# A change to a kernel

A Trainium2 kernel in raw Bass. Each change is traced through the code before it is run; then its result is given, and at the end why.

## The inputs

From the reference program:

~~~python
D_MODEL = 1024
BATCH = 1
SEQ = 2048
DEPTH = 1
D_MIX = D_MODEL
D_LRU = D_MIX // 2
LRU_HEADS = 8
LRU_HEAD_DIM = D_LRU // LRU_HEADS
LRU_CONV = 4
LRU_C = 8.0
D_POOL = D_MIX - D_LRU
POOL_WINDOWS = (2, 4, 8, 16)
POOL_GROUPS = len(POOL_WINDOWS)
POOL_GROUP_DIM = D_POOL // POOL_GROUPS
D_IN = 2 * D_LRU + D_POOL
D_FF = 3 * D_MODEL
FFN_CONV = 3
D_PLE = 256
EPS = 1e-6
kernel_name = 'hybrid_rglru_pool_block'
_drawn_inputs = setup_inputs
def setup_inputs(seed: int = 0) -> dict:
    key = jax.random.key(seed)
    ks = jax.random.split(key, 26)
    f32 = jnp.float32
    def nrm(k, shape, fan_in):
        return jax.random.normal(k, shape, f32) * (fan_in ** -0.5)
    def gain(k, shape):
        return 1.0 + 0.05 * jax.random.normal(k, shape, f32)
    def small(k, shape):
        return 0.02 * jax.random.normal(k, shape, f32)
    a_target = jax.random.uniform(ks[9], (DEPTH, D_LRU), f32, 0.9, 0.999)
    base = a_target ** (1.0 / LRU_C)
    lam = jnp.log(base) - jnp.log1p(-base)
    return {
        'x': jax.random.normal(ks[0], (BATCH, SEQ, D_MODEL), f32),
        'p': jax.random.normal(ks[1], (DEPTH, BATCH, SEQ, D_PLE), f32),
        'g_mix': gain(ks[2], (DEPTH, D_MODEL)),
        'w_in': nrm(ks[3], (DEPTH, D_MODEL, D_IN), D_MODEL),
        'w_conv_lru': nrm(ks[4], (DEPTH, LRU_CONV, D_LRU), LRU_CONV),
        'b_conv_lru': small(ks[5], (DEPTH, D_LRU)),
        'w_a': nrm(ks[6], (DEPTH, LRU_HEADS, LRU_HEAD_DIM, LRU_HEAD_DIM), LRU_HEAD_DIM),
        'b_a': small(ks[7], (DEPTH, D_LRU)),
        'w_x': nrm(ks[8], (DEPTH, LRU_HEADS, LRU_HEAD_DIM, LRU_HEAD_DIM), LRU_HEAD_DIM),
        'b_x': small(ks[10], (DEPTH, D_LRU)),
        'lam': lam,
        'w_pool': nrm(ks[11], (DEPTH, POOL_GROUPS, POOL_GROUP_DIM, POOL_GROUP_DIM), POOL_GROUP_DIM),
        'b_pool': small(ks[12], (DEPTH, D_POOL)),
        'pool_scale': gain(ks[13], (DEPTH, D_POOL)),
        'w_out': nrm(ks[14], (DEPTH, D_MIX, D_MODEL), D_MIX),
        'g_ffn': gain(ks[15], (DEPTH, D_MODEL)),
        'w_up': nrm(ks[16], (DEPTH, D_MODEL, 2 * D_FF), D_MODEL),
        'w_conv_ffn': nrm(ks[17], (DEPTH, FFN_CONV, 2 * D_FF), FFN_CONV),
        'b_conv_ffn': small(ks[18], (DEPTH, 2 * D_FF)),
        'w_down': nrm(ks[19], (DEPTH, D_FF, D_MODEL), D_FF),
        'g_ple': gain(ks[20], (DEPTH, D_MODEL)),
        'w_ple_gate': nrm(ks[21], (DEPTH, D_MODEL, D_MODEL), D_MODEL),
        'b_ple_gate': small(ks[22], (DEPTH, D_MODEL)),
        'w_ple_proj': nrm(ks[23], (DEPTH, D_PLE, D_MODEL), D_PLE),
        'g_final': gain(ks[24], (D_MODEL,)),
    }
def setup_inputs(seed=0):
    import zlib
    import numpy as np
    out = dict(_drawn_inputs(seed))
    spreads = {}
    factors = {'b_a': 36.713,
     'b_x': 28.019,
     'b_pool': 4.837,
     'b_conv_ffn': 4.577,
     'g_ple': 8.0,
     'b_ple_gate': 47.963}
    for name, (base, spread) in spreads.items():
        noise = np.random.default_rng([zlib.crc32(name.encode()), seed]).standard_normal(out[name].shape)
        drawn = base * np.exp(spread * noise) if base else spread * noise
        out[name] = __import__('jax').numpy.asarray(drawn.astype(out[name].dtype))
    for name, factor in factors.items():
        out[name] = (out[name] * factor).astype(out[name].dtype)
    return out
~~~

## The kernel

This version passes the check below. Parts that the changes do not touch are left out, as marked.

~~~python
from contextlib import ExitStack, contextmanager
import concourse.bass as bass
from concourse import mybir
F32 = mybir.dt.float32
F32R = mybir.dt.float32r
ALU = mybir.AluOpType
ACT = mybir.ActivationFunctionType
P = 128
SEQ, D = 2048, 1024
BLOCK = 1024
BLOCKS = SEQ // BLOCK
BANK = 512
HALVES = BLOCK // BANK
DT = D // P
GROUPS = 4
WINDOWS = (2, 4, 8, 16)
HALO_POOL = 16
LRU_TAPS, FFN_TAPS = 4, 3
HALO_LRU, HALO_FFN = LRU_TAPS - 1, FFN_TAPS - 1
LRU_C = 8.0
EPS = 1e-6
FF = 3 * D
PLE_TILES = 2
CHUNK = 8
CHUNKS = FF // P // CHUNK
KP = 4
PANEL = KP * P
RING = 4
WIDE = BLOCK + HALO_POOL
def plan():
    jobs, panels, ends = {}, {}, []
    used = 0
    def job(name, n_panels):
        nonlocal used
        jobs[name] = len(ends)
# ... lines 36 to 53 stand in the diff
    for c in range(CHUNKS):
        for j in range(CHUNK):
            job(("gate", c, j), 2)
# ... lines 57 to 65 stand in the diff
JOBS, PANELS, ENDS = plan()
NJ, NP = len(ENDS), ENDS[-1]
CJ, CP = 3 * CHUNK, 6 * CHUNK
# ... lines 69 to 71 left out
def _cols():
    at = 0
    for name, n in (("g_mix", DT), ("g_ffn", DT), ("g_ple", DT), ("g_final", DT), ("w_lru", LRU_TAPS * GROUPS),
                    ("b_lru", GROUPS), ("b_a", GROUPS), ("b_x", GROUPS), ("lam", GROUPS), ("b_pool", GROUPS),
                    ("pool_scale", GROUPS), ("b_gate", DT), ("ffn", CHUNKS * CHUNK * 2 * (FFN_TAPS + 1))):
        COLS[name] = at
        at += n
# ... lines 79 to 84 stand in the diff
        self.base, self.k = 0, 0
    def mark(self, ins):
        ins.then_inc(self.sem, 1)
        self.k += 1
        return self.base + self.k
    def link(self, ins):
        self.eng.wait_ge(self.sem, self.mark(ins))
# ... lines 92 to 102 left out
def build(nc, xT, pT, wpan, par_d, outT):
    with ExitStack() as ctx:
        def sb(name, shape, dt=F32):
            return ctx.enter_context(nc.sbuf_tensor(name, shape, dt))
        def sem(name):
            return ctx.enter_context(nc.semaphore(name))
# ... lines 109 to 115 stand in the diff
        AG = sb("AG", [P, WIDE])
        AV = sb("AV", [P, WIDE])
        RS = sb("RS", [P, BLOCK])
        raw = [sb(f"raw{i}", [P, PANEL]) for i in range(RING)]
        whi = [sb(f"whi{i}", [P, PANEL], F32R) for i in range(RING)]
        wlo = [sb(f"wlo{i}", [P, PANEL], F32R) for i in range(RING)]
# ... lines 122 to 129 left out
        state = sb("state", [P, GROUPS])
        means = sb("means", [P, P])
        eps_t = sb("eps_t", [P, 1])
        decay = sb("decay", [P, GROUPS])
        ndecay = sb("ndecay", [P, GROUPS])
# ... lines 135 to 142 stand in the diff
        p_in = sem("p_in")
        panel_in = [sem(f"panel_in{i}") for i in range(RING)]
        panel_hi, panel_lo = sem("panel_hi"), sem("panel_lo")
        jobs_done = sem("jobs_done")
        slot_free = [sem(f"slot_free{i}") for i in range(RING)]
# ... lines 148 to 158 stand in the diff
        g_sum, v_sum, g_conv, g_act = sem("g_sum"), sem("v_sum"), sem("g_conv"), sem("g_act")
        f_raw, f_hi, f_ready = sem("f_raw"), sem("f_hi"), sem("f_ready")
        p_hi, p_ready = sem("p_hi"), sem("p_ready")
        sg_ready, h_done = sem("sg_ready"), sem("h_done")
        out_ready = sem("out_ready")
        out_written = [sem(f"out_written{i}") for i in range(4)]
        dve_chain, act_chain = sem("dve_chain"), sem("act_chain")
        sp_dve, sp_act = sem("sp_dve"), sem("sp_act")
        def col(name, i):
            return par[:, COLS[name] + i:COLS[name] + i + 1]
# ... lines 169 to 171 left out
        def job_count(b, j):
            return b * NJ + j + 1
        def free_count(b, j):
            return b * (NJ // RING) + j // RING + 1
        x_tiles = xT.rearrange("(k p) (b t) -> b p k t", p=P, t=BLOCK)
        p_tiles = pT.rearrange("(k p) (b t) -> b p k t", p=P, t=BLOCK)
        out_tiles = outT.rearrange("(k p) (b t) -> b p k t", p=P, t=BLOCK)
        panel_groups = wpan.rearrange("(g s) p c -> g s p c", s=RING)
        GROUPS_OF_PANELS = NP // RING
# ... lines 181 to 189 stand in the diff
                    sync.wait_ge(panel_lo, (b * GROUPS_OF_PANELS + g) * RING + (s + 1 - RING))
# ... lines 191 to 219 stand in the diff
                sync.wait_ge(out_written[q], BLOCKS * 16 + 16)
        @block.gpsimd
        def _(pool):
            for q in range(4):
                pool.sem_inc(out_written[q], 16)
        @block.tensor
        def _(pe):
# ... lines 227 to 242 left out
            def projection(b, j, n, rhs, tiles, ready=None, at=0, block_jobs=None, block_panels=None):
                pe.wait_ge(slot_free[j % RING], (b * (NJ // RING) if block_jobs is None else block_jobs) + j // RING + 1)
                bp = b * NP if block_panels is None else block_panels
                for i in range(0, tiles, KP):
                    mm = panel_products(bp, n + i // KP, j, rhs, i, min(KP, tiles - i),
                                        i == 0, i + KP >= tiles, ready)
                mm.then_inc(jobs_done, 1)
# ... lines 250 to 313 stand in the diff
        def _(act):
            def split(b, first, last, after=None, base=None):
                bp, bg, bj = base or (b * NP, b * (NP // RING), b * NJ)
                if after is not None and last > first:
                    act.wait_ge(jobs_done, bj + after + 1)
                for n in range(first, last):
                    act.wait_ge(panel_in[n % RING], (bg + n // RING) * 16 + 16)
# ... lines 321 to 361 stand in the diff
                    act.wait_ge(jobs_done, job_count(b, jx))
                    nc.scalar.activation(I, slot[jx % RING][:], ACT.Sigmoid, bias=col("b_x", m)
                                         ).then_inc(slot_free[jx % RING], 1)
# ... lines 365 to 400 stand in the diff
                    pairs = b * (CHUNKS * CHUNK) + c * CHUNK
                    at = c * CHUNK_PAR + COLS["ffn"]
                    nc.scalar.copy(cpar_act[:], par[:, bass.ds(at, CHUNK_PAR)]).then_inc(act_chain, 1)
                    act.wait_ge(act_chain, b * CHUNKS + c + 1)
                    for j in range(CHUNK):
                        refill(b, JOBS[("gate", 0, j)], base)
                        act.wait_ge(ug_ready, pairs + j + 1)
                        nc.scalar.activation(AG[:, 0:BLOCK], WG[:, HALO_FFN:HALO_FFN + BLOCK], ACT.Identity,
                                             bias=taps(cpar_act, j, 0, 3), scale=taps(cpar_act, j, 0, 2)
                                             ).then_inc(g_sum, 1)
                        act.wait_ge(g_conv, pairs + j + 1)
                        nc.scalar.activation(AG[:, 0:BLOCK], AG[:, 0:BLOCK], ACT.Gelu_apprx_tanh).then_inc(g_act, 1)
                        refill(b, JOBS[("val", 0, j)], base)
                        act.wait_ge(uv_ready, pairs + j + 1)
                        nc.scalar.activation(AV[:, 0:BLOCK], WV[:, HALO_FFN:HALO_FFN + BLOCK], ACT.Identity,
# ... lines 416 to 428 stand in the diff
                for k, tile in enumerate((WG, WV)):
# ... lines 430 to 436 stand in the diff
                    refill(b, jg)
                    act.wait_ge(slot_free[jg % RING], free_count(b, jg) + 1)
# ... lines 439 to 446 stand in the diff
            chain = Chain(dve, dve_chain, DVE_PER_BLOCK)
            def f32(ap):
                return ap.bitcast(F32)
# ... lines 450 to 454 left out
            def refill(j, bp):
                split((ENDS[j - 1] if j else 0) + RING, ENDS[j] + RING, bp)
            def scaled_out(b, j, dst, bj=None, bs=None):
                dve.wait_ge(jobs_done, (b * NJ if bj is None else bj) + j + 1)
                v.tensor_tensor(dst, slot[j % RING][:], RS[:], ALU.mult).then_inc(slot_free[j % RING], 1)
                dve.wait_ge(slot_free[j % RING], (b * (NJ // RING) if bs is None else bs) + j // RING + 2)
            def norm_tile(b, n, m, g):
                if g is not None:
                    dve.wait_ge(u_hi, b * (3 * DT) + n * DT + m + 1)
# ... lines 464 to 478 stand in the diff
                dve.wait_ge(slot_free[j % RING], free_count(b, j) + 1)
                chain.link(v.tensor_scalar(t, t, -0.5, 1.5, ALU.mult, ALU.add))
                return chain.mark(v.tensor_tensor(RS[:], RS[:], t, ALU.mult))
# ... lines 482 to 486 left out
            chain.link(v.memset(state[:], 0.0))
            chain.link(v.memset(ratio[:], 1.0))
            for g, w in enumerate(WINDOWS):
# ... lines 490 to 495 stand in the diff
            lam = par[:, COLS["lam"]:COLS["lam"] + GROUPS]
            dve.wait_ge(zeroed, 1)
# ... lines 498 to 507 left out
            chain.link(v.tensor_scalar(neg, lam, -1.0, 0.0, ALU.mult, ALU.max))
            chain.link(v.tensor_tensor(q, q, neg, ALU.add))
            chain.link(v.tensor_scalar(decay[:], q, LRU_C, None, ALU.mult))
# ... lines 511 to 572 stand in the diff
                        src, dst, w = dst, (AV if dst is AG else AG), 2 * w
                    chain.link(v.tensor_tensor(src[:, HALO_POOL:2 * HALO_POOL], src[:, HALO_POOL:2 * HALO_POOL],
# ... lines 575 to 591 stand in the diff
                    dve.wait_ge(jobs_done, job_count(b, j))
                    if m % 2 == 0:
                        dve.wait_ge(x_again[m // 2], b * 16 + 16)
                    v.tensor_tensor(H[:, m, :], slot[j % RING][:], H[:, m, :], ALU.add
                                    ).then_inc(slot_free[j % RING], 1)
                    refill(j, bp)
                    norm_tile(b, 1, m, col("g_ffn", m))
                ffn_scale = rstd(b, 1)
                def chunk(c, last):
                    bp_c, bj, bs = b * NP + c * CP, b * NJ + c * CJ, b * (NJ // RING) + c * (CJ // RING)
                    pairs = b * (CHUNKS * CHUNK) + c * CHUNK
                    v.tensor_copy(cpar_dve[:], par[:, bass.ds(c * CHUNK_PAR + COLS["ffn"], CHUNK_PAR)])
# ... lines 604 to 610 stand in the diff
                        i = (2 * j + stream) * HALO_FFN
                        v.tensor_copy(work[:, 0:HALO_FFN], halo_c[:, i:i + HALO_FFN])
                        if (j, stream) == (0, 0):
                            dve.wait_ge(dve_chain, ffn_scale)
# ... lines 615 to 633 left out
                    for m in range(DT):
                        jj = JOBS[("down", 0, m)]
                        dve.wait_ge(jobs_done, bj + jj + 1)
                        v.tensor_tensor(H[:, m, :], slot[jj % RING][:], H[:, m, :], ALU.add
                                        ).then_inc(slot_free[jj % RING], 1)
# ... lines 639 to 650 stand in the diff
                    jg, jp = JOBS[("pg", m)], JOBS[("pp", m)]
                    scaled_out(b, jg, WG[:, 0:BLOCK])
                    refill(jg, bp)
                    dve.wait_ge(sg_ready, b * DT + m + 1)
                    dve.wait_ge(jobs_done, job_count(b, jp))
                    v.tensor_tensor(WV[:, 0:BLOCK], slot[jp % RING][:], WG[:, 0:BLOCK], ALU.mult
                                    ).then_inc(slot_free[jp % RING], 1)
                    refill(jp, bp)
# ... lines 659 to 670 stand in the diff
    w_in, w_out, w_up, w_down, w_gate, w_proj = (
# ... lines 672 to 705 left out
    w_lru = np.asarray(i["w_conv_lru"])[0].reshape(LRU_TAPS, GROUPS, P).transpose(2, 1, 0).reshape(P, -1)
    return np.concatenate([tiles(i["g_mix"]), tiles(i["g_ffn"]), tiles(i["g_ple"]), tiles(i["g_final"]), w_lru,
                           tiles(i["b_conv_lru"]), tiles(i["b_a"]), tiles(i["b_x"]), tiles(i["lam"]),
                           tiles(i["b_pool"]), tiles(i["pool_scale"]), tiles(i["b_ple_gate"]), ffn], axis=1)
# ... lines 710 to 726 left out
~~~

## The check

Each version is built for the chip and then run in the instruction-level simulator with its race detector on. The run must end, and the outputs must be finite and agree with the reference within bounds. A version can fail by a data race, a semaphore race, a deadlock, NaN or inf, wrong values, a read of memory that it has not written, or a refusal by the build. The simulator fills memory that was never written with NaN and refuses most reads of bytes that still belong to an earlier tile. The race detector takes semaphore waits and drains, with what follows from them, as order. Queue order serves between TensorE's matmuls and transposes, except in the row-tile case below; on another engine it does not order a compute instruction's write after an earlier compute instruction's read, whatever the distance. It also counts as data races, when nothing orders them, two engines on one PSUM bank and 32-partition quadrant, reads included; two matmuls from different row tiles of one tiling mode into one bank and quadrant; and two Pool instructions in which different Q7 cores both read or both write the same 16 partitions, the cores being counted from each operand's start partition. A wait on an engine's compute instruction covers its earlier compute instructions. Most reads of SBUF or PSUM bytes last written under another tensor's name are refused, padding included.

## Change 1, to the kernel above

~~~diff
--- before.py
+++ after.py
@@ -36,18 +36,15 @@
         panels[name] = used
         used += n_panels
         ends.append(used)
-    def gates(m):
-        job(("a", m), 0)
-        job(("x", m), 0)
-        job(("pool", m), 1)
     job("stat0", 0)
     for m in range(GROUPS):
         job(("L", m), 2)
-        if m:
-            gates(m - 1)
-        job(("G", m), 2)
         job(("P", m), 2)
-    gates(GROUPS - 1)
+        job(("a", m), 0)
+        job(("x", m), 0)
+        job(("G", m), 0)
+        job(("pool", m), 3)
+        panels[("G", m)] = panels[("pool", m)] + 1
     for m in range(DT):
         job(("out", m), 2)
     job("stat1", 0)
@@ -57,9 +54,10 @@
             job(("val", c, j), 2)
         for m in range(DT):
             job(("down", c, m), 2)
-    job("stat2", 0)
     for m in range(DT):
         job(("pg", m), 2)
+        if m == 0:
+            job("stat2", 0)
         job(("pp", m), 1)
     job("stat3", 0)
     return jobs, panels, ends
@@ -79,6 +77,8 @@
     return at
 NPAR = _cols()
 CHUNK_PAR = CHUNK * 2 * (FFN_TAPS + 1)
+X_SQUARES = {3: range(0, 3), 4: range(3, 6), 5: range(6, 8)}
+U_BLOCK = (CHUNKS + 2) * DT
 class Chain:
     def __init__(self, eng, sem, per_block):
         self.eng, self.sem, self.per_block = eng, sem, per_block
@@ -109,7 +109,12 @@
         H = sb("H", [P, DT, BLOCK])
         Uhi = sb("Uhi", [P, DT, BLOCK], F32R)
         Ulo = sb("Ulo", [P, DT, BLOCK], F32R)
-        Yhi = sb("Yhi", [P, DT, BLOCK], F32R)
+        Y_A = sb("Y_A", [P, DT // 2, BLOCK], F32R)
+        with nc.sbuf_tensor("XQ", [P, DT // 2, BLOCK], F32) as XQ:
+            pass
+        Y_B = sb("Y_B", [P, DT // 2, BLOCK], F32R)
+        with nc.sbuf_tensor("XN", [P, DT, BLOCK], F32) as XN:
+            pass
         Ylo = sb("Ylo", [P, DT, BLOCK], F32R)
         WG = sb("WG", [P, WIDE])
         WV = sb("WV", [P, WIDE])
@@ -135,8 +140,9 @@
         pbs = sb("pbs", [P, GROUPS])
         sp = sb("sp", [P, 5 * GROUPS])
         slot = [ctx.enter_context(nc.psum_tensor(f"slot{i}", [P, BLOCK], F32)) for i in range(RING)]
-        X = [H[:, 0, :], H[:, 1, :]]
-        G, PO, R, I, S, T = (H[:, k, :] for k in range(2, 8))
+        X, G, PO, R, I, S, T = (H[:, k, :] for k in range(7))
+        def yhi(k):
+            return (Y_A if k < DT // 2 else Y_B)[:, k % (DT // 2), :]
         par_in = sem("par_in")
         x_in = [sem(f"x_in{i}") for i in range(4)]
         x_again = [sem(f"x_again{i}") for i in range(4)]
@@ -148,11 +154,12 @@
         zeroed = sem("zeroed")
         u_hi, u_ready = sem("u_hi"), sem("u_ready")
         sq_ready, ss_added = sem("sq_ready"), sem("ss_added")
-        rms_ready, rstd_ready = sem("rms_ready"), sem("rstd_ready")
+        xsq_ready, xss_added = sem("xsq_ready"), sem("xss_added")
+        ln_ready, rms_ready = sem("ln_ready"), sem("rms_ready")
         zl_ready, xc_sum, xc_ready = sem("zl_ready"), sem("xc_sum"), sem("xc_ready")
         xh_ready, gates_in = sem("xh_ready"), sem("gates_in")
         tanh_ready, decay_ready, onemin_ready = sem("tanh_ready"), sem("decay_ready"), sem("onemin_ready")
-        mult_ready, gelu_ready = sem("mult_ready"), sem("gelu_ready")
+        mult_ready, gelu_ready, asq_ready = sem("mult_ready"), sem("gelu_ready"), sem("asq_ready")
         y_raw, y_hi, y_ready = sem("y_raw"), sem("y_hi"), sem("y_ready")
         pooled_raw, pooled_hi, pool_in = sem("pooled_raw"), sem("pooled_hi"), sem("pool_in")
         ug_ready, uv_ready = sem("ug_ready"), sem("uv_ready")
@@ -181,9 +188,9 @@
         block = ctx.enter_context(nc.Block())
         @block.sync
         def _(sync):
-            def x_load(b, sems):
+            def x_load(b, tile, sems):
                 for q in range(4):
-                    sync.dma_start(H[:, 2 * q:2 * q + 2, :], x_tiles[b, :, 2 * q:2 * q + 2, :]
+                    sync.dma_start(tile[:, 2 * q:2 * q + 2, :], x_tiles[b, :, 2 * q:2 * q + 2, :]
                                    ).then_inc(sems[q], 16)
             def panel_group(b, g, static_g=None):
                 for s in range(RING):
@@ -191,29 +198,29 @@
                     sync.dma_start(raw[s][:], panel_groups[g if static_g is None else static_g, s]
                                    ).then_inc(panel_in[s], 16)
             sync.dma_start(par[:], par_d).then_inc(par_in, 16)
+            x_load(0, XN, x_in)
             for s in range(RING):
                 sync.dma_start(raw[s][:], panel_groups[0, s]).then_inc(panel_in[s], 16)
             with sync.Fori(0, BLOCKS) as b:
-                for q in range(4):
-                    sync.wait_ge(out_written[q], b * 16 + 16)
-                    sync.dma_start(H[:, 2 * q:2 * q + 2, :], x_tiles[b, :, 2 * q:2 * q + 2, :]
-                                   ).then_inc(x_in[q], 16)
                 mix_groups = PANELS[("out", 0)] // RING
                 with sync.Fori(1, mix_groups + 1) as g:
                     panel_group(b, g)
                 sync.wait_ge(y_ready, b * DT + DT)
-                x_load(b, x_again)
-                ffn_groups = PANELS["stat2"] // RING
-                with sync.Fori(mix_groups + 1, ffn_groups) as g:
+                x_load(b, H, x_again)
+                ffn_groups = PANELS[("pg", 0)] // RING
+                with sync.Fori(mix_groups + 1, ffn_groups + 1) as g:
                     panel_group(b, g)
                 sync.wait_ge(f_ready, b * (CHUNKS * CHUNK) + CHUNKS * CHUNK)
                 for k, tile in enumerate((WG, WV)):
                     sync.dma_start(tile[:, 0:BLOCK], p_tiles[b, :, k, :]).then_inc(p_in, 16)
-                with sync.Fori(ffn_groups, GROUPS_OF_PANELS) as g:
+                with sync.If(b < BLOCKS - 1):
+                    sync.wait_ge(jobs_done, job_count(b, JOBS[("down", CHUNKS - 1, DT - 1)]))
+                    x_load((b + 1) % BLOCKS, XN, x_in)
+                with sync.Fori(ffn_groups + 1, GROUPS_OF_PANELS) as g:
                     panel_group(b, g)
                 panel_group(b, GROUPS_OF_PANELS, 0)
                 for q in range(4):
-                    sync.wait_ge(out_ready, b * DT + 2 * q + 2)
+                    sync.wait_ge(out_ready, (b + 1) * DT + 2 * q + 2)
                     sync.dma_start(out_tiles[b, :, 2 * q:2 * q + 2, :], H[:, 2 * q:2 * q + 2, :]
                                    ).then_inc(out_written[q], 16)
             for q in range(4):
@@ -250,64 +257,75 @@
             def u(k):
                 return Uhi[:, k, :], Ulo[:, k, :]
             def y(k):
-                return Yhi[:, k, :], Ylo[:, k, :]
+                return yhi(k), Ylo[:, k, :]
+            def p_tile(k):
+                return Y_A[:, k, :], Y_A[:, PLE_TILES + k, :]
             def stat(b, n):
                 j = JOBS[f"stat{n}"]
-                pe.wait_ge(ss_added, b * (4 * (DT - 1)) + (n + 1) * (DT - 1))
+                if n:
+                    pe.wait_ge(ss_added, b * (3 * (DT - 1)) + n * (DT - 1))
+                else:
+                    pe.wait_ge(xss_added, (b + 1) * (DT - 1))
                 pe.wait_ge(slot_free[j % RING], free_count(b, j))
                 for h in range(HALVES):
                     t = slice(h * BANK, (h + 1) * BANK)
-                    mm = pe.matmul(slot[j % RING][:, t], means[:], AV[:, t], start=True, stop=True)
+                    mm = pe.matmul(slot[j % RING][:, t], means[:], AV[:, t] if n else XQ[:, 0, t],
+                                   start=True, stop=True)
                 mm.then_inc(jobs_done, 1)
-            def gates(b, m):
-                n = PANELS[("pool", m)]
+            def small(b, name, i, tile, m, ready):
+                n, j = PANELS[("a", m)], JOBS[(name, m)]
                 pe.wait_ge(panel_lo, b * NP + n + 1)
-                for i, (name, tile, ready) in enumerate((("a", 2 * m + 1, gates_in), ("x", 2 * m + 1, gates_in),
-                                                         ("pool", 2 * m, pool_in))):
-                    j = JOBS[(name, m)]
-                    pe.wait_ge(ready, b * GROUPS + m + 1)
-                    pe.wait_ge(slot_free[j % RING], free_count(b, j))
-                    hi, lo = y(tile)
-                    w = slice(i * P, (i + 1) * P)
-                    passes = ((whi, hi), (whi, lo), (wlo, hi))
-                    for q, (stat_, mov) in enumerate(passes):
-                        for h in range(HALVES):
-                            t = slice(h * BANK, (h + 1) * BANK)
-                            mm = pe.matmul(slot[j % RING][:, t], stat_[n % RING][:, w], mov[:, t],
-                                           start=q == 0, stop=q == 2)
-                    mm.then_inc(jobs_done, 1)
-            def after_norm(b, n):
-                return lambda k: (u_ready, b * (3 * DT) + n * DT + k + 1)
+                pe.wait_ge(ready, b * GROUPS + m + 1)
+                pe.wait_ge(slot_free[j % RING], free_count(b, j))
+                hi, lo = y(tile)
+                w = slice(i * P, (i + 1) * P)
+                passes = ((whi, hi), (whi, lo), (wlo, hi))
+                for q, (stat_, mov) in enumerate(passes):
+                    for h in range(HALVES):
+                        t = slice(h * BANK, (h + 1) * BANK)
+                        mm = pe.matmul(slot[j % RING][:, t], stat_[n % RING][:, w], mov[:, t],
+                                       start=q == 0, stop=q == 2)
+                mm.then_inc(jobs_done, 1)
+            def first_of_block(b):
+                return lambda k: (u_ready, b * U_BLOCK + k + 1)
+            def u_valid(b, c):
+                return lambda k: (u_ready, b * U_BLOCK + (c + 1) * DT + k + 1)
             pe.wait_ge(zeroed, 1)
             with pe.Fori(0, BLOCKS) as b:
-                stat(b, 0)
                 for m in range(GROUPS):
-                    for name in ("L", "G", "P"):
-                        projection(b, JOBS[(name, m)], PANELS[(name, m)], u, DT,
-                                   after_norm(b, 0) if (name, m) == ("L", 0) else None)
-                        if name == "L" and m:
-                            gates(b, m - 1)
-                gates(b, GROUPS - 1)
+                    projection(b, JOBS[("L", m)], PANELS[("L", m)], u, DT, first_of_block(b) if m == 0 else None)
+                    if m == 0:
+                        stat(b, 0)
+                    projection(b, JOBS[("P", m)], PANELS[("P", m)], u, DT)
+                    small(b, "a", 0, 2 * m + 1, m, gates_in)
+                    small(b, "x", 1, 2 * m + 1, m, gates_in)
+                    projection(b, JOBS[("G", m)], PANELS[("G", m)], u, DT)
+                    small(b, "pool", 2, 2 * m, m, pool_in)
                 for m in range(DT):
                     projection(b, JOBS[("out", m)], PANELS[("out", m)], y, DT,
                                (lambda k: (y_ready, b * DT + k + 1)) if m == 0 else None)
+                first_job, first_panel = JOBS[("gate", 0, 0)], PANELS[("gate", 0, 0)]
+                projection(b, first_job, first_panel, u, DT, u_valid(b, 0))
                 stat(b, 1)
                 with pe.Fori(0, CHUNKS) as c:
                     jb = b * (NJ // RING) + c * (CJ // RING)
                     pb = b * NP + c * CP
                     for j in range(CHUNK):
                         for name in ("gate", "val"):
-                            projection(b, JOBS[(name, 0, j)], PANELS[(name, 0, j)], u, DT,
-                                       after_norm(b, 1) if (name, j) == ("gate", 0) else None,
-                                       block_jobs=jb, block_panels=pb)
+                            if (name, j) != ("gate", 0):
+                                projection(b, JOBS[(name, 0, j)], PANELS[(name, 0, j)], u, DT,
+                                           block_jobs=jb, block_panels=pb)
                     for m in range(DT):
                         projection(b, JOBS[("down", 0, m)], PANELS[("down", 0, m)], y, CHUNK,
                                    (lambda k: (f_ready, b * (CHUNKS * CHUNK) + c * CHUNK + k + 1)) if m == 0 else None,
                                    block_jobs=jb, block_panels=pb)
+                    projection(b, first_job + CJ, first_panel + CP, u, DT, u_valid(b, c + 1),
+                               block_jobs=jb, block_panels=pb)
                 stat(b, 2)
                 for m in range(DT):
-                    projection(b, JOBS[("pg", m)], PANELS[("pg", m)], u, DT, after_norm(b, 2) if m == 0 else None)
-                    projection(b, JOBS[("pp", m)], PANELS[("pp", m)], y, PLE_TILES,
+                    if m:
+                        projection(b, JOBS[("pg", m)], PANELS[("pg", m)], u, DT)
+                    projection(b, JOBS[("pp", m)], PANELS[("pp", m)], p_tile, PLE_TILES,
                                (lambda k: (p_ready, b * PLE_TILES + k + 1)) if m == 0 else None)
                 stat(b, 3)
         @block.scalar
@@ -321,41 +339,58 @@
                     nc.scalar.activation(whi[n % RING][:], raw[n % RING][:], ACT.Copy).then_inc(panel_hi, 1)
             def refill(b, j, base=None):
                 split(b, (ENDS[j - 1] if j else 0) + RING, ENDS[j] + RING, j, base)
-            def norm_tile(b, n, m, g, ready=()):
-                for w in ready:
-                    act.wait_ge(*w)
+            def norm_tile(b, n, m, g, ready):
+                act.wait_ge(*ready)
                 if g is not None:
                     nc.scalar.activation(Uhi[:, m, :], H[:, m, :], ACT.Copy, scale=g).then_inc(u_hi, 1)
                 if m >= 2:
-                    act.wait_ge(ss_added, b * (4 * (DT - 1)) + n * (DT - 1) + m - 1)
+                    act.wait_ge(ss_added, b * (3 * (DT - 1)) + (n - 1) * (DT - 1) + m - 1)
                 nc.scalar.activation((AG if m else AV)[:, 0:BLOCK], H[:, m, :], ACT.Square).then_inc(sq_ready, 1)
+            def x_square(b, m):
+                if m % 2 == 0:
+                    act.wait_ge(x_in[m // 2], b * 16 + 16)
+                if m >= 4:
+                    act.wait_ge(xss_added, b * (DT - 1) + m - 3)
+                nc.scalar.activation(XQ[:, (m - 1) % 3 + 1 if m else 0, :], XN[:, m, :], ACT.Square
+                                     ).then_inc(xsq_ready, 1)
+            def x_hi(b, m):
+                if m % 2 == 0:
+                    act.wait_ge(x_in[m // 2], b * 16 + 16)
+                nc.scalar.activation(Uhi[:, m, :], XN[:, m, :], ACT.Copy, scale=col("g_mix", m)).then_inc(u_hi, 1)
             def rms(b, n):
                 j = JOBS[f"stat{n}"]
-                act.wait_ge(jobs_done, job_count(b, j))
-                nc.scalar.activation(RS[:], slot[j % RING][:], ACT.Sqrt, bias=eps_t[:]).then_inc(rms_ready, 1)
+                act.wait_ge(jobs_done, job_count(b, j) + (n < 2))
+                nc.scalar.activation(RS[:], slot[j % RING][:], ACT.Ln, bias=eps_t[:]).then_inc(ln_ready, 1)
+                act.wait_ge(ln_ready, b * 4 + n + 1)
+                nc.scalar.activation(RS[:], RS[:], ACT.Exp, scale=-0.5).then_inc(rms_ready, 1)
             act.wait_ge(par_in, 16)
             lam = par[:, COLS["lam"]:COLS["lam"] + GROUPS]
             nc.scalar.activation(sp[:, 0:GROUPS], lam, ACT.Abs).then_inc(sp_act, 1)
             act.wait_ge(sp_act, 1)
             nc.scalar.activation(sp[:, 0:GROUPS], sp[:, 0:GROUPS], ACT.Exp, scale=-1.0).then_inc(sp_act, 1)
+            x_hi(0, 0)
             split(0, 0, RING)
+            for m in range(1, DT):
+                x_hi(0, m)
+            for m in range(DT):
+                x_square(0, m)
             act.wait_ge(zeroed, 1)
             act.wait_ge(sp_dve, 1)
             with act.Fori(0, BLOCKS) as b:
-                for m in range(DT):
-                    norm_tile(b, 0, m, col("g_mix", m),
-                              [(x_in[m // 2], b * 16 + 16)] if m % 2 == 0 else [])
+                act.wait_ge(out_ready, (b + 1) * DT)
                 rms(b, 0)
-                def recurrence_input(m):
-                    j = JOBS[("L", m)]
-                    refill(b, j)
+                for m in range(GROUPS):
+                    jl, jp, ja, jx, jg, jo = (JOBS[(n, m)] for n in ("L", "P", "a", "x", "G", "pool"))
+                    refill(b, jl)
+                    if m == 0:
+                        for q in range(4):
+                            act.wait_ge(out_written[q], b * 16 + 16)
                     act.wait_ge(zl_ready, b * GROUPS + m + 1)
-                    nc.scalar.activation(X[m % 2], WG[:, HALO_LRU:HALO_LRU + BLOCK], ACT.Identity,
+                    nc.scalar.activation(X, WG[:, HALO_LRU:HALO_LRU + BLOCK], ACT.Identity,
                                          bias=col("b_lru", m), scale=col("w_lru", 4 * m + 3)).then_inc(xc_sum, 1)
                     act.wait_ge(xc_ready, b * GROUPS + m + 1)
-                    nc.scalar.activation(Yhi[:, 2 * m + 1, :], X[m % 2], ACT.Copy).then_inc(xh_ready, 1)
-                def recurrence(m):
-                    ja, jx, jp = (JOBS[(n, m)] for n in ("a", "x", "pool"))
+                    nc.scalar.activation(yhi(2 * m + 1), X, ACT.Copy).then_inc(xh_ready, 1)
+                    refill(b, jp)
                     act.wait_ge(jobs_done, job_count(b, ja))
                     nc.scalar.activation(R, slot[ja % RING][:], ACT.Sigmoid, bias=col("b_a", m)
                                          ).then_inc(slot_free[ja % RING], 1)
@@ -365,36 +400,27 @@
                     act.wait_ge(slot_free[ja % RING], free_count(b, ja) + 1)
                     nc.scalar.activation(S, R, ACT.Tanh, scale=decay[:, m:m + 1]).then_inc(tanh_ready, 1)
                     nc.scalar.activation(R, R, ACT.Exp, scale=ndecay[:, m:m + 1]).then_inc(decay_ready, 1)
-                    act.wait_ge(jobs_done, job_count(b, jp))
-                    nc.scalar.activation(PO, slot[jp % RING][:], ACT.Identity, bias=pbs[:, m:m + 1],
-                                         scale=col("pool_scale", m)).then_inc(slot_free[jp % RING], 1)
-                    act.wait_ge(slot_free[jp % RING], free_count(b, jp) + 1)
-                    nc.scalar.activation(Yhi[:, 2 * m, :], PO, ACT.Copy).then_inc(y_hi, 1)
-                    refill(b, jp)
+                    act.wait_ge(decay_ready, b * GROUPS + m + 1)
+                    nc.scalar.activation(T, R, ACT.Square).then_inc(asq_ready, 1)
+                    act.wait_ge(pooled_raw, b * GROUPS + m + 1)
+                    src = AV if m % 2 == 0 else AG
+                    nc.scalar.activation(yhi(2 * m), src[:, HALO_POOL:WIDE], ACT.Copy).then_inc(pooled_hi, 1)
                     act.wait_ge(onemin_ready, b * GROUPS + m + 1)
-                    nc.scalar.activation(S, S, ACT.Sqrt, scale=2.0).then_inc(mult_ready, 1)
-                    act.wait_ge(y_raw, b * GROUPS + m + 1)
-                    nc.scalar.activation(Yhi[:, 2 * m + 1, :], S, ACT.Copy).then_inc(y_hi, 1)
-                def gate_and_pool(m):
-                    jg, jp = JOBS[("G", m)], JOBS[("P", m)]
-                    refill(b, jg)
+                    nc.scalar.activation(S, S, ACT.Sqrt).then_inc(mult_ready, 1)
                     act.wait_ge(slot_free[jg % RING], free_count(b, jg) + 1)
                     nc.scalar.activation(G, G, ACT.Gelu_apprx_tanh).then_inc(gelu_ready, 1)
-                    refill(b, jp)
-                    act.wait_ge(pooled_raw, b * GROUPS + m + 1)
-                    src = AV if m % 2 == 0 else AG
-                    nc.scalar.activation(Yhi[:, 2 * m, :], src[:, HALO_POOL:WIDE], ACT.Copy).then_inc(pooled_hi, 1)
-                for m in range(GROUPS + 1):
-                    if m < GROUPS:
-                        recurrence_input(m)
-                    if m:
-                        recurrence(m - 1)
-                    if m < GROUPS:
-                        gate_and_pool(m)
+                    act.wait_ge(jobs_done, job_count(b, jo))
+                    nc.scalar.activation(PO, slot[jo % RING][:], ACT.Identity, bias=pbs[:, m:m + 1],
+                                         scale=col("pool_scale", m)).then_inc(slot_free[jo % RING], 1)
+                    refill(b, jo)
+                    act.wait_ge(slot_free[jo % RING], free_count(b, jo) + 1)
+                    nc.scalar.activation(yhi(2 * m), PO, ACT.Copy).then_inc(y_hi, 1)
+                    act.wait_ge(y_raw, b * GROUPS + m + 1)
+                    nc.scalar.activation(yhi(2 * m + 1), S, ACT.Copy).then_inc(y_hi, 1)
                 for m in range(DT):
                     j = JOBS[("out", m)]
                     refill(b, j)
-                    norm_tile(b, 1, m, col("g_ffn", m), [(slot_free[j % RING], free_count(b, j) + 1)])
+                    norm_tile(b, 1, m, col("g_ffn", m), (slot_free[j % RING], free_count(b, j) + 1))
                 rms(b, 1)
                 def chunk(c, last):
                     base = (b * NP + c * CP, b * (NP // RING) + c * (CP // RING), b * NJ + c * CJ)
@@ -416,13 +442,13 @@
                                              bias=taps(cpar_act, j, 1, 3), scale=taps(cpar_act, j, 1, 2)
                                              ).then_inc(v_sum, 1)
                         act.wait_ge(f_raw, pairs + j + 1)
-                        nc.scalar.activation(Yhi[:, j, :], AV[:, 0:BLOCK], ACT.Copy).then_inc(f_hi, 1)
+                        nc.scalar.activation(yhi(j), AV[:, 0:BLOCK], ACT.Copy).then_inc(f_hi, 1)
                     for m in range(DT):
                         j = JOBS[("down", 0, m)]
                         refill(b, j, base)
                         if last:
                             jl = JOBS[("down", c, m)]
-                            norm_tile(b, 2, m, col("g_ple", m), [(slot_free[jl % RING], free_count(b, jl) + 1)])
+                            norm_tile(b, 2, m, col("g_ple", m), (slot_free[jl % RING], free_count(b, jl) + 1))
                 with act.Fori(0, CHUNKS - 1) as c:
                     chunk(c, False)
                 chunk(CHUNKS - 1, True)
@@ -430,7 +456,7 @@
                     if k == 0:
                         act.wait_ge(jobs_done, job_count(b, JOBS[("down", CHUNKS - 1, DT - 1)]))
                         act.wait_ge(p_in, b * 32 + 32)
-                    nc.scalar.activation(Yhi[:, k, :], tile[:, 0:BLOCK], ACT.Copy).then_inc(p_hi, 1)
+                    nc.scalar.activation(yhi(k), tile[:, 0:BLOCK], ACT.Copy).then_inc(p_hi, 1)
                 rms(b, 2)
                 for m in range(DT):
                     jg, jp = JOBS[("pg", m)], JOBS[("pp", m)]
@@ -439,8 +465,18 @@
                     nc.scalar.activation(WG[:, 0:BLOCK], WG[:, 0:BLOCK], ACT.Sigmoid, bias=col("b_gate", m)
                                          ).then_inc(sg_ready, 1)
                     refill(b, jp)
-                    norm_tile(b, 3, m, None, [(h_done, b * DT + m + 1)])
+                    norm_tile(b, 3, m, None, (h_done, b * DT + m + 1))
+                    if m in X_SQUARES:
+                        with act.If(b < BLOCKS - 1):
+                            for k in X_SQUARES[m]:
+                                x_square(b + 1, k)
+                with act.If(b < BLOCKS - 1):
+                    for m in range(DT // 2):
+                        x_hi(b + 1, m)
                 rms(b, 3)
+                with act.If(b < BLOCKS - 1):
+                    for m in range(DT // 2, DT):
+                        x_hi(b + 1, m)
         @block.vector
         def _(dve):
             v = nc.vector
@@ -464,15 +500,23 @@
                     v.scalar_tensor_tensor(Ulo[:, m, :], H[:, m, :], g, f32(Uhi[:, m, :]), ALU.mult, ALU.subtract
                                            ).then_inc(u_ready, 1)
                 if m:
-                    dve.wait_ge(sq_ready, b * (4 * DT) + n * DT + m + 1)
+                    dve.wait_ge(sq_ready, b * (3 * DT) + (n - 1) * DT + m + 1)
                     if m >= 2:
-                        dve.wait_ge(ss_added, b * (4 * (DT - 1)) + n * (DT - 1) + m - 1)
+                        dve.wait_ge(ss_added, b * (3 * (DT - 1)) + (n - 1) * (DT - 1) + m - 1)
                     v.tensor_tensor(AV[:, 0:BLOCK], AV[:, 0:BLOCK], AG[:, 0:BLOCK], ALU.add).then_inc(ss_added, 1)
+            def x_sum(b, m):
+                dve.wait_ge(xsq_ready, b * DT + m + 1)
+                if m >= 2:
+                    dve.wait_ge(xss_added, b * (DT - 1) + m - 1)
+                v.tensor_tensor(XQ[:, 0, :], XQ[:, 0, :], XQ[:, (m - 1) % 3 + 1, :], ALU.add).then_inc(xss_added, 1)
+            def x_lo(b, m):
+                dve.wait_ge(u_hi, b * (3 * DT) + m + 1)
+                v.scalar_tensor_tensor(Ulo[:, m, :], XN[:, m, :], col("g_mix", m), f32(Uhi[:, m, :]),
+                                       ALU.mult, ALU.subtract).then_inc(u_ready, 1)
             def rstd(b, n):
                 j = JOBS[f"stat{n}"]
                 t = AV[:, 0:BLOCK]
                 dve.wait_ge(rms_ready, b * 4 + n + 1)
-                chain.link(v.reciprocal(RS[:], RS[:]))
                 chain.link(v.tensor_tensor(t, RS[:], RS[:], ALU.mult))
                 v.scalar_tensor_tensor(t, slot[j % RING][:], eps_t[:], t, ALU.add, ALU.mult
                                        ).then_inc(slot_free[j % RING], 1)
@@ -490,6 +534,7 @@
                 for t in range(w - 1):
                     chain.link(v.memset(ratio[:, g * HALO_POOL + t:g * HALO_POOL + t + 1], w / (t + 1.0)))
             dve.sem_inc(zeroed, 1)
+            dve.sem_inc(out_ready, DT)
             for s in range(RING):
                 dve.sem_inc(slot_free[s], 1)
             e, z, z2, q, neg = (sp[:, i * GROUPS:(i + 1) * GROUPS] for i in range(5))
@@ -511,62 +556,40 @@
             chain.link(v.tensor_scalar(ndecay[:], q, -LRU_C, None, ALU.mult))
             v.tensor_tensor(pbs[:], par[:, COLS["b_pool"]:COLS["b_pool"] + GROUPS],
                             par[:, COLS["pool_scale"]:COLS["pool_scale"] + GROUPS], ALU.mult).then_inc(sp_dve, 1)
+            x_lo(0, 0)
             split(0, RING, 0)
+            for m in range(1, DT):
+                x_lo(0, m)
+            for m in range(1, DT):
+                x_sum(0, m)
             before = chain.k
             with dve.Fori(0, BLOCKS) as b:
                 chain.block(b, before)
                 bp = b * NP
-                for m in range(DT):
-                    norm_tile(b, 0, m, col("g_mix", m))
                 dve.wait_ge(dve_chain, rstd(b, 0))
-                def recurrence_input(m):
-                    j = JOBS[("L", m)]
+                for m in range(GROUPS):
+                    jl, jp, ja, jx, jg, jo = (JOBS[(n, m)] for n in ("L", "P", "a", "x", "G", "pool"))
                     halo = halo_lru[:, m * HALO_LRU:(m + 1) * HALO_LRU]
                     v.tensor_copy(WG[:, 0:HALO_LRU], halo)
-                    scaled_out(b, j, WG[:, HALO_LRU:HALO_LRU + BLOCK])
+                    scaled_out(b, jl, WG[:, HALO_LRU:HALO_LRU + BLOCK])
                     v.tensor_copy(halo, WG[:, BLOCK:BLOCK + HALO_LRU]).then_inc(zl_ready, 1)
-                    refill(j, bp)
+                    refill(jl, bp)
                     dve.wait_ge(xc_sum, b * GROUPS + m + 1)
                     for t in (2, 1, 0):
-                        tap = v.scalar_tensor_tensor(X[m % 2], WG[:, t:t + BLOCK], col("w_lru", 4 * m + t), X[m % 2],
+                        tap = v.scalar_tensor_tensor(X, WG[:, t:t + BLOCK], col("w_lru", 4 * m + t), X,
                                                      ALU.mult, ALU.add)
                         if t:
                             chain.link(tap)
                         else:
                             tap.then_inc(xc_ready, 1)
                     dve.wait_ge(xh_ready, b * GROUPS + m + 1)
-                    v.tensor_tensor(Ylo[:, 2 * m + 1, :], X[m % 2], f32(Yhi[:, 2 * m + 1, :]), ALU.subtract
+                    v.tensor_tensor(Ylo[:, 2 * m + 1, :], X, f32(yhi(2 * m + 1)), ALU.subtract
                                     ).then_inc(gates_in, 1)
-                def recurrence(m):
-                    jx, jp = JOBS[("x", m)], JOBS[("pool", m)]
-                    dve.wait_ge(tanh_ready, b * GROUPS + m + 1)
-                    chain.link(v.tensor_scalar(T, S, 1.0, None, ALU.add))
-                    chain.link(v.reciprocal(T, T))
-                    v.tensor_tensor(S, S, T, ALU.mult).then_inc(onemin_ready, 1)
-                    dve.wait_ge(slot_free[jx % RING], free_count(b, jx) + 1)
-                    input_gated = chain.mark(v.tensor_tensor(I, I, X[m % 2], ALU.mult))
-                    dve.wait_ge(y_hi, b * DT + 2 * m + 1)
-                    v.tensor_tensor(Ylo[:, 2 * m, :], PO, f32(Yhi[:, 2 * m, :]), ALU.subtract).then_inc(y_ready, 1)
-                    refill(jp, bp)
-                    dve.wait_ge(dve_chain, input_gated)
-                    dve.wait_ge(mult_ready, b * GROUPS + m + 1)
-                    chain.link(v.tensor_tensor(I, I, S, ALU.mult))
-                    dve.wait_ge(decay_ready, b * GROUPS + m + 1)
-                    chain.link(v.tensor_tensor_scan(S, R, I, state[:, m:m + 1], ALU.mult, ALU.add))
-                    chain.link(v.tensor_copy(state[:, m:m + 1], S[:, BLOCK - 1:BLOCK]))
-                    dve.wait_ge(gelu_ready, b * GROUPS + m + 1)
-                    v.tensor_tensor(S, S, G, ALU.mult).then_inc(y_raw, 1)
-                    dve.wait_ge(y_hi, b * DT + 2 * m + 2)
-                    v.tensor_tensor(Ylo[:, 2 * m + 1, :], S, f32(Yhi[:, 2 * m + 1, :]), ALU.subtract
-                                    ).then_inc(y_ready, 1)
-                def gate_and_pool(m):
-                    jg, jp = JOBS[("G", m)], JOBS[("P", m)]
-                    scaled_out(b, jg, G)
-                    refill(jg, bp)
                     halo = halo_pool[:, m * HALO_POOL:(m + 1) * HALO_POOL]
                     v.tensor_copy(WV[:, 0:HALO_POOL], halo)
                     scaled_out(b, jp, WV[:, HALO_POOL:WIDE])
                     chain.link(v.tensor_copy(halo, WV[:, BLOCK:WIDE]))
+                    refill(jp, bp)
                     src, dst, w = WV, AG, 1
                     while w < WINDOWS[m]:
                         chain.link(v.tensor_tensor(dst[:, 2 * w:WIDE], src[:, 2 * w:WIDE], src[:, w:WIDE - w], ALU.add))
@@ -575,17 +598,29 @@
                                                ratio[:, m * HALO_POOL:(m + 1) * HALO_POOL], ALU.mult))
                     v.scalar_tensor_tensor(dst[:, HALO_POOL:WIDE], src[:, HALO_POOL:WIDE], 1.0 / w,
                                            WV[:, HALO_POOL:WIDE], ALU.mult, ALU.subtract).then_inc(pooled_raw, 1)
-                    refill(jp, bp)
+                    dve.wait_ge(slot_free[jx % RING], free_count(b, jx) + 1)
+                    input_gated = chain.mark(v.tensor_tensor(I, I, X, ALU.mult))
+                    dve.wait_ge(tanh_ready, b * GROUPS + m + 1)
+                    dve.wait_ge(asq_ready, b * GROUPS + m + 1)
+                    v.scalar_tensor_tensor(S, T, 1.0, S, ALU.add, ALU.mult).then_inc(onemin_ready, 1)
                     dve.wait_ge(pooled_hi, b * GROUPS + m + 1)
-                    v.tensor_tensor(Ylo[:, 2 * m, :], dst[:, HALO_POOL:WIDE], f32(Yhi[:, 2 * m, :]), ALU.subtract
+                    v.tensor_tensor(Ylo[:, 2 * m, :], dst[:, HALO_POOL:WIDE], f32(yhi(2 * m)), ALU.subtract
                                     ).then_inc(pool_in, 1)
-                for m in range(GROUPS + 1):
-                    if m < GROUPS:
-                        recurrence_input(m)
-                    if m:
-                        recurrence(m - 1)
-                    if m < GROUPS:
-                        gate_and_pool(m)
+                    dve.wait_ge(dve_chain, input_gated)
+                    dve.wait_ge(mult_ready, b * GROUPS + m + 1)
+                    chain.link(v.tensor_tensor(I, I, S, ALU.mult))
+                    dve.wait_ge(decay_ready, b * GROUPS + m + 1)
+                    chain.link(v.tensor_tensor_scan(S, R, I, state[:, m:m + 1], ALU.mult, ALU.add))
+                    chain.link(v.tensor_copy(state[:, m:m + 1], S[:, BLOCK - 1:BLOCK]))
+                    scaled_out(b, jg, G)
+                    dve.wait_ge(gelu_ready, b * GROUPS + m + 1)
+                    v.tensor_tensor(S, S, G, ALU.mult).then_inc(y_raw, 1)
+                    refill(jo, bp)
+                    dve.wait_ge(y_hi, b * DT + 2 * m + 1)
+                    v.tensor_tensor(Ylo[:, 2 * m, :], PO, f32(yhi(2 * m)), ALU.subtract).then_inc(y_ready, 1)
+                    dve.wait_ge(y_hi, b * DT + 2 * m + 2)
+                    v.tensor_tensor(Ylo[:, 2 * m + 1, :], S, f32(yhi(2 * m + 1)), ALU.subtract
+                                    ).then_inc(y_ready, 1)
                 v.memset(ratio[:], 1.0)
                 for m in range(DT):
                     j = JOBS[("out", m)]
@@ -604,7 +639,7 @@
                     chain.link(v.tensor_copy(halo_c[:], halo_ffn[:, bass.ds(c, 1), :]))
                     def f_lo(j):
                         dve.wait_ge(f_hi, pairs + j + 1)
-                        v.tensor_tensor(Ylo[:, j, :], AV[:, 0:BLOCK], f32(Yhi[:, j, :]), ALU.subtract
+                        v.tensor_tensor(Ylo[:, j, :], AV[:, 0:BLOCK], f32(yhi(j)), ALU.subtract
                                         ).then_inc(f_ready, 1)
                     def conv(j, stream, work, acc, ready, summed):
                         jj = JOBS[(("gate", "val")[stream], 0, j)]
@@ -639,12 +674,14 @@
                         refill(jj, bp_c)
                         if last:
                             norm_tile(b, 2, m, col("g_ple", m))
+                        elif m == 0:
+                            dve.sem_inc(u_ready, DT)
                 with dve.Fori(0, CHUNKS - 1) as c, chain.loop(c, CHUNKS - 1, DVE_PER_CHUNK):
                     chunk(c, False)
                 chunk(CHUNKS - 1, True)
                 for k, tile in enumerate((WG, WV)):
                     dve.wait_ge(p_hi, b * PLE_TILES + k + 1)
-                    v.tensor_tensor(Ylo[:, k, :], tile[:, 0:BLOCK], f32(Yhi[:, k, :]), ALU.subtract
+                    v.tensor_tensor(yhi(PLE_TILES + k), tile[:, 0:BLOCK], f32(yhi(k)), ALU.subtract
                                     ).then_inc(p_ready, 1)
                 dve.wait_ge(dve_chain, rstd(b, 2))
                 for m in range(DT):
@@ -659,12 +696,20 @@
                     dve.wait_ge(slot_free[jp % RING], free_count(b, jp) + 1)
                     v.tensor_tensor(H[:, m, :], H[:, m, :], WV[:, 0:BLOCK], ALU.add).then_inc(h_done, 1)
                     norm_tile(b, 3, m, None)
+                    if m in X_SQUARES:
+                        with dve.If(b < BLOCKS - 1):
+                            for k in X_SQUARES[m]:
+                                if k:
+                                    x_sum(b + 1, k)
+                with dve.If(b < BLOCKS - 1):
+                    for m in range(DT):
+                        x_lo(b + 1, m)
                 dve.wait_ge(dve_chain, rstd(b, 3))
                 for m in range(DT):
                     v.scalar_tensor_tensor(H[:, m, :], H[:, m, :], col("g_final", m), RS[:], ALU.mult, ALU.mult
                                            ).then_inc(out_ready, 1)
                 chain.end()
-DVE_PER_BLOCK = 141
+DVE_PER_BLOCK = 129
 DVE_PER_CHUNK = 25
 def pack_panels(i):
     import numpy as np
~~~

### Trace

1. Diff, in order.
- `plan()`: per m the jobs become L, P, a, x, G, pool. The pool job owns 3 panels, with G at pool+1. `stat2` moves behind `pg` 0.
- Constants: `X_SQUARES`, `U_BLOCK` = 40.
- SBUF: `Yhi` splits into `Y_A` and `Y_B`. `XQ` and `XN` are allocated and released just ahead of `Y_B` and `Ylo`. Mixer temporaries are H[0..6].
- Semaphores: `xsq_ready`, `xss_added`, `ln_ready`, `asq_ready` arrive; `rstd_ready` goes.
- Sync: x goes to `XN`, prefetched under `If`. One more panel group precedes the p loads. The `out_ready` target rises by DT.
- PE: L0 precedes stat0, gate 0 precedes stat1, each next gate (finally pg0) is issued at the chunk's end, and p uses Y_A[0..3].
- ACT/DVE: `x_hi`, `x_lo`, `x_square`, `x_sum`; Ln/Exp for rstd; a reordered mixer; 1-a² from tanh and a²; `DVE_PER_BLOCK` 129.

2. Plan counts. Jobs: 1 + 24 + 8 + 1 + 72 + 17 + 1 = 124 = 31·4. Panels: 28 + 16 + 144 + 24 = 212 = 53·4. `("a", m)` and `("pool", m)` share panel n0, and G takes n0+1, n0+2. `refill(jl)` fills n0 and n0+1 over L's panels, `refill(jp)` fills n0+2 and n0+3 over P's, and `refill(jo)` fills n0+4..n0+6 only after pool, the last reader of n0..n0+2. The ring holds. The packing lines are left out.

3. Does running L0 (job 1, slot 1) before stat0 (job 0, slot 0) let a wait pass early? `rms` waits `job_count(b, j) + (n < 2)`, so 2, which is both jobs; L0 waiters also ask 2. Likewise stat1 is job 33 and gate 0 job 34. After chunk c, `first_job + CJ` gives 58, 82, 106; job 106 is pg0 with panel 44+144 = 188 = `PANELS[("pg", 0)]`, and stat2 is 107, so PE order equals job order there. CJ is a multiple of 4, so the slots agree.

4. `u_ready`: 8 from x, 8 from norm 1, `dve.sem_inc(u_ready, DT)` in chunks 0 and 1, and 8 from norm 2, 40 per block. `u_valid(b, c+1)` at c=0 asks 17..24, at c=2 asks 33..40, exactly norm 2's tiles. Block 1's L0 asks 41.., supplied by `x_lo(b + 1, m)`. `u_hi` is 24 per block with `x_hi` first. `sq_ready` is 24, `ss_added` 21, and stat n asks 21b+7n; all agree.

5. Aliases. `XQ` (16 KiB) is released before `Y_B` of equal size, and `XN` (32 KiB) before `Ylo` of equal size, so each pair shares bytes and the footprint does not grow. Can a read meet the other name's bytes? Block 0: DMA fills XN, then `x_hi`, `x_square` and `x_lo` read it. `Ylo[1]` is first written after `xh_ready`, when ACT's reads are behind it, and DVE's own reads are behind the L0 job it waited for. Y_B is first written at m=2, after stat0 consumed XQ[0]. Block 1: the prefetch waits job 105, the last down, the last reader of Ylo and Y_B. PLE keeps p in Y_A[0..1] and its remainder in Y_A[2..3], so neither alias is touched. Every Y tile is rewritten before out and down read it.

6. XQ ring: m=0 goes to 0, then 1,2,3,1,2,3,1. `x_square(4)` asks `xss_added` 7b+1, so x_sum(1) has read slot 1; m=7 asks 4, the add that read slot 1 for m=4. Deadlock in PLE? ACT at m=4 needs x_sum(1), x_sum(2), issued by DVE at m=3; ACT at m=5 needs sums 3 and 4, issued at m=4. No cycle. In the prelude ACT finishes all `x_hi` before x_square(4), so DVE passes `x_lo` and reaches x_sum(1).

7. End of block: DVE runs all eight `x_lo` before `rstd(b, 3)`, while ACT issues x_hi 4..7 after `rms(b, 3)`. That rms needs only stat3, fed by earlier `ss_added`. It closes. Uhi is overwritten after ACT waited for pg7's slot release, so PE's reads are done.

8. Sync: group 47 now precedes the p loads. It waits for panel 187 to be split, which follows down m=5 of chunk 2; downs do not need p. Then job 105 is awaited and needs panels up to 187 only. Groups 48 onwards follow, and pg1 needs 192 without any dependence on XN. No cycle.

9. H and RS across blocks. Before the first X write ACT waits every `out_written[q]` at 16b+16; block 0 uses Pool's increment. DVE's X, G and S writes follow ACT results. `rms(b, 0)` waits `out_ready` (b+1)·8, with 8 preset, so RS is not overwritten under the final scaling. Sync's target (b+1)·8+2q+2 matches.

10. Mixer hazards. T = R² waits `decay_ready`, and DVE waits `asq_ready` and `tanh_ready`. ACT's next T write has passed `onemin_ready`. X at m+1 follows `zl_ready` m+1, behind DVE's I·X, Ylo and S reads of m. `yhi(2m)` is overwritten by PO after the pool job, which needed `pool_in`, so DVE's subtraction and PE are done. AV read at m=0 by that subtraction is rewritten at m=1 only after later linked DVE operations, so the earlier read is covered. The slot sequence for m=0 is L1, P2, a3, x0, G1, pool2; each former tenant is freed by an instruction ahead of the need. DVE's `refill(jo)` waits for ACT's refill after pool, which DVE has already enabled.

11. Is Exp overwriting R right behind Tanh's read of R a new exposure? That pair is unaltered context, and no new dependence is attached to its order: the new Square reads R after `decay_ready`. The Trainium skill calls ScalarE strict FIFO, but that alone would not prove completion; the altered part carries its own wait.

12. Arithmetic. With a = e^-y, tanh(y)·(1+a²) = 1-a², so Sqrt needs no scale of 2. RS = exp(-0.5·ln(ms+eps)), then one Newton step removes the table error; the Trainium skill speaks of table accuracy in ulps, and the step squares it. Ln and Exp are separated by `ln_ready`. Chain count: minus 4 reciprocals in four rstd calls, minus 2 links in each of 4 mixer passes, so 141-12 = 129.

13. PSUM and operands: stat reads fp32 `XQ[:, 0, t]` in 512-column halves, one bank each. ACT's Ln and Exp precede DVE's slot read through `rms_ready`. Vector instructions have one PSUM tensor input. The prelude's `x_hi` reads `par` after `par_in`; `eps_t` is used after `zeroed`.

14. Forecast: no fault found. The riskiest new access is the XN prefetch over Ylo while the block is still running; the wait on job 105 together with p's move into Y_A closes it. Remaining doubt lies in the released-tensor aliasing and the unprinted packing lines. The version should pass.

Verdict before the run: it passes the check (chance of passing: 84 in 100).

### Result

The version passed the check.

## Why change 1 passed

A near version failed with a data race:

~~~text
RaceCondition: Single-core race (core 0)
WRITE(RS) without proper synchronization with prior op WRITE(RS) which is DVE instruction #805, but this WRITE is only synchronized with DVE instructions through #801.
Prior Instruction I-7572 : DVE TensorTensor wait:S[dve_chain]>=R[DVE_tmp_7569] out=[dt.float32@RS_set:[[1024, 128], [1, 1024]]] in=[dt.float32@RS_set:[[1024, 128], [1, 1024]], dt.float32@AV_set:[[1040, 128], [1, 1024]]] op=AluOpType.mult  update:S[dve_chain]++1
[cut]
~~~

From that version to this one:

~~~diff
--- before.py
+++ after.py
@@ -221,5 +221,5 @@
                 panel_group(b, GROUPS_OF_PANELS, 0)
                 for q in range(4):
-                    sync.wait_ge(out_ready, b * DT + 2 * q + 2)
+                    sync.wait_ge(out_ready, (b + 1) * DT + 2 * q + 2)
                     sync.dma_start(out_tiles[b, :, 2 * q:2 * q + 2, :], H[:, 2 * q:2 * q + 2, :]
                                    ).then_inc(out_written[q], 16)
@@ -378,4 +378,5 @@
             act.wait_ge(sp_dve, 1)
             with act.Fori(0, BLOCKS) as b:
+                act.wait_ge(out_ready, (b + 1) * DT)
                 rms(b, 0)
                 for m in range(GROUPS):
@@ -534,4 +535,5 @@
                     chain.link(v.memset(ratio[:, g * HALO_POOL + t:g * HALO_POOL + t + 1], w / (t + 1.0)))
             dve.sem_inc(zeroed, 1)
+            dve.sem_inc(out_ready, DT)
             for s in range(RING):
                 dve.sem_inc(slot_free[s], 1)
~~~

The easiest place to break was `RS` between blocks. In the earlier kernel ACT's block opened with `x_in` waits. Sync loaded x into `H` only after `out_written`, which followed `out_ready`, so the next `rms(b, 0)` came after the last block's final scaling. With x prefetched into `XN`, that chain is gone: `x_lo(b + 1, m)` runs before `rstd(b, 3)`, so L0 and stat0 of block 1 can finish without it.

The near version shows the result. Its prior op is a `TensorTensor` mult from `RS` and `AV` into `RS`, updating `dve_chain`: the last line of `rstd`. The message does not name the later write; likely it is the Ln of block 1's `rms(b, 0)`. #801 is likely the last `x_lo`, as `rstd` issues four instructions, ending at #805.

The differing lines restore the order. `act.wait_ge(out_ready, (b + 1) * DT)` asks 8 in block 0, met by `dve.sem_inc(out_ready, DT)`, and 16 in block 1, met only by all eight final scalings of block 0. Those follow `dve.wait_ge(dve_chain, rstd(b, 3))` and read `RS`, so both the write and the reads are covered. Sync's target moved up by the same 8. The deciding rule, that off TensorE a write is ordered only by waits and drains, with what follows from them, comes from the stated check and the message.

On a chip. No chip run of this version is shown, and a pass in the simulator leaves that open.

The trace in hindsight. The forecast was right. Step 9 decided it: it tied `rms(b, 0)` to `out_ready` at (b+1)·8 with 8 preset, and gave `RS` as the reason. Step 14 ranked the `XN` prefetch over `Ylo` as the riskiest access, while the near run failed on `RS`; the prefetch is held by the job 105 wait, as steps 5 and 8 say. Step 11 rested partly on unaltered context for the Tanh and Exp pair on `R`. The pass settles, for the checker only, that pair, the released-tensor aliasing and the left-out packing lines.

To carry over. When a load is moved into its own buffer so that the next block may start early, list every other buffer, such as a shared scale tile, that the old load's wait also protected, and find the new wait for each.
